# A change to a kernel

A Trainium2 kernel in Tile. Each change is traced through the code before it is run; then its result is given, and at the end why.

## The inputs

From the reference program:

~~~python
D_MODEL = 1024
BATCH = 1
SEQ = 4096
DEPTH = 1
CHUNK = 64
Q_BLOCK = 128
EPS = 1e-6
N_HEADS_A = 8
N_KV_A = 2
HEAD_DIM = 64
ROT_DIM = HEAD_DIM // 4
ROPE_THETA = 500000.0
N_IDX_HEADS = 8
IDX_DIM = 32
IDX_ROT_DIM = IDX_DIM // 4
TOPK_MAX = 256
WIDTH_A = N_HEADS_A * HEAD_DIM
POOL_WINDOWS = (2, 4, 8, 16)
N_POOL_GROUPS = 4
POOL_GROUP_DIM = 128
WIDTH_B = N_POOL_GROUPS * POOL_GROUP_DIM
N_BRANCHES = 2
SPLIT_SIZES = (
    WIDTH_A,
    N_KV_A * HEAD_DIM,
    N_KV_A * HEAD_DIM,
    N_IDX_HEADS * IDX_DIM,
    IDX_DIM,
    N_IDX_HEADS,
    WIDTH_A,
    WIDTH_B,
    WIDTH_B,
    N_BRANCHES * D_MODEL,
)
D_IN = int(sum(SPLIT_SIZES))
SPLIT_POINTS = [int(s) for s in np.cumsum(SPLIT_SIZES)[:-1]]
kernel_name = "hybrid_dsa_pool_gated_block"
_drawn_inputs = setup_inputs
def setup_inputs(seed: int = 0) -> dict:
    key = jax.random.key(seed)
    ks = jax.random.split(key, 13)
    f32 = jnp.float32
    x = jax.random.normal(ks[0], (BATCH, SEQ, D_MODEL), f32)
    offsets = jax.random.randint(ks[1], (BATCH, 1), 0, 100000, dtype=jnp.int32)
    positions = (jnp.arange(SEQ, dtype=jnp.int32)[None, :] + offsets).astype(jnp.int32)
    norm_g = 1.0 + 0.02 * jax.random.normal(ks[2], (DEPTH, D_MODEL), f32)
    w_in = jax.random.normal(ks[3], (DEPTH, D_MODEL, D_IN), f32) * D_MODEL ** -0.5
    merge_bias = 0.02 * jax.random.normal(ks[4], (DEPTH, N_BRANCHES, D_MODEL), f32)
    q_norm_g = 1.0 + 0.02 * jax.random.normal(ks[5], (DEPTH, HEAD_DIM), f32)
    k_norm_g = 1.0 + 0.02 * jax.random.normal(ks[6], (DEPTH, HEAD_DIM), f32)
    pool_w = jax.random.normal(ks[7], (DEPTH, N_POOL_GROUPS, POOL_GROUP_DIM, POOL_GROUP_DIM), f32) * POOL_GROUP_DIM ** -0.5
    pool_scale = 1.0 + 0.1 * jax.random.normal(ks[8], (DEPTH, WIDTH_B), f32)
    w_branch_a = jax.random.normal(ks[9], (DEPTH, WIDTH_A, D_MODEL), f32) * WIDTH_A ** -0.5
    w_branch_b = jax.random.normal(ks[10], (DEPTH, WIDTH_B, D_MODEL), f32) * WIDTH_B ** -0.5
    w_out = jax.random.normal(ks[11], (DEPTH, D_MODEL, D_MODEL), f32) * D_MODEL ** -0.5
    return {"x": x, "positions": positions, "norm_g": norm_g, "w_in": w_in,
            "merge_bias": merge_bias, "q_norm_g": q_norm_g, "k_norm_g": k_norm_g,
            "pool_w": pool_w, "pool_scale": pool_scale, "w_branch_a": w_branch_a,
            "w_branch_b": w_branch_b, "w_out": w_out}
def setup_inputs(seed=0):
    import zlib
    import numpy as np
    out = dict(_drawn_inputs(seed))
    spreads = {}
    factors = {'norm_g': 5.536, 'merge_bias': 8.0, 'q_norm_g': 8.0, 'k_norm_g': 8.0}
    for name, (base, spread) in spreads.items():
        noise = np.random.default_rng([zlib.crc32(name.encode()), seed]).standard_normal(out[name].shape)
        drawn = base * np.exp(spread * noise) if base else spread * noise
        out[name] = __import__('jax').numpy.asarray(drawn.astype(out[name].dtype))
    for name, factor in factors.items():
        out[name] = (out[name] * factor).astype(out[name].dtype)
    return out
~~~

## The kernel

This version passes the check below. Parts that the changes do not touch are left out, as marked.

~~~python
import math
from contextlib import ExitStack
from statistics import NormalDist
import numpy as np
import concourse.bass as bass
import concourse.tile as tile
from concourse import mybir
F32 = mybir.dt.float32
F32R = mybir.dt.float32r
BF = mybir.dt.bfloat16
I32 = mybir.dt.int32
U8 = mybir.dt.uint8
AF = mybir.ActivationFunctionType
OP = mybir.AluOpType
AX = mybir.AxisListType
PSUM = bass.MemoryType.PSUM
DRAM = bass.MemoryType.DRAM
S, D, P = 4096, 1024, 128
NB = S // P
KT = D // P
CH = 512
NCH = S // CH
EPS = 1e-6
C_Q, C_K, C_V, C_QI, C_KI, C_WI = 0, 512, 640, 768, 1024, 1056
C_ZA, C_U, C_ZB, C_GA, C_GB = 1064, 1576, 2088, 2600, 3624
NROW = 1064
INV_FREQ = [1.0, 0.1939227432012558, 0.03760603070259094, 0.007292664609849453,
            0.0014142135623842478, 0.00027424818836152554, 5.3182957344688475e-05,
            1.0313385246263351e-05,
            1.0, 0.03760603070259094, 0.0014142135623842478, 5.3182957344688475e-05]
# ... lines 31 to 36 stand in the diff
SGN = 1
WR = 2
WWAIT = 5
RL = 4
RLAG = 1
CHN = 4.0
SLK = 0.3
BKE = 2.0
BKA = 1.5
BKD = 3.0
PSS = 0.2
AHEAD = 0.03
def bc(ap, shape):
    return ap.to_broadcast(shape)
class K:
    def __init__(self, tc, a):
        self.tc, self.nc, self.a = tc, tc.nc, a
        self.es = ExitStack()
        self.cp = self.es.enter_context(tc.tile_pool(name="consts", reuse_waits="tile", bufs=1))
        self.dp = self.es.enter_context(tc.tile_pool(name="scratch", bufs=1, space=DRAM))
    def consts(self):
        nc, cp, a = self.nc, self.cp, self.a
        self.esi = ExitStack()
        ci = self.ci = self.esi.enter_context(self.tc.tile_pool(name="constsi", reuse_waits="tile", bufs=1))
        self.flag = cp.tile([P, NB], F32, name="flag")
        self.es1 = ExitStack()
        c1 = self.es1.enter_context(self.tc.tile_pool(name="consts1", reuse_waits="tile", bufs=1))
        ii = c1.tile([P, P], I32, name="ii")
        nc.gpsimd.iota(ii, pattern=[[1, P]], base=0, channel_multiplier=-1)
        self.ident = cp.tile([P, P], F32, name="ident")
        nc.vector.tensor_scalar(self.ident, ii, 0.0, None, op0=OP.is_equal)
        self.kis = ci.tile([P, S], F32R, name="kis")
        self.wi = ci.tile([P, NB, 8], F32, name="wi")
        self.qn2 = ci.tile([P, NB, 9], F32, name="qn2")
        self.cst = cp.tile([P, a["cst"].shape[1]], F32, name="cst")
# ... lines 72 to 74 left out
    def tables(self, pt):
        nc, a = self.nc, self.a
        with self.tc.tile_pool(name="prep", reuse_waits="tile", bufs=1) as sp:
            rows = sp.tile([28, P], F32, name="rows")
            nc.sync.dma_start(rows[0:8], a["norm_g"].rearrange("o (t p) -> (o t) p", p=P))
            nc.sync.dma_start(rows[8:24], a["merge_bias"].rearrange("o b (t p) -> (o b t) p", p=P))
            nc.sync.dma_start(rows[24:28], a["pool_scale"].rearrange("o (t p) -> (o t) p", p=P))
# ... lines 82 to 84 left out
            nc.sync.dma_start(gq[:, 0], bass.AP(tensor=a["q_norm_g"].tensor, offset=a["q_norm_g"].offset,
                                                ap=[[0, P], [1, 64]]))
            nc.sync.dma_start(gq[:, 1], bass.AP(tensor=a["k_norm_g"].tensor, offset=a["k_norm_g"].offset,
                                                ap=[[0, P], [1, 64]]))
            nc.sync.dma_start(self.cst, a["cst"])
            nc.vector.tensor_scalar(self.gqk[:, 0:8], bc(gq[:, 0:1], [P, 8, 64]), 0.125, None, op0=OP.mult)
            nc.vector.tensor_copy(self.gqk[:, 8:10], bc(gq[:, 1:2], [P, 2, 64]))
            pos_f = sp.tile([NB, P], F32, name="pos_f")
            nc.vector.tensor_copy(pos_f, pos_i)
            nc.tensor.transpose(pt[:, 0:28], rows, self.ident[:28, :28])
            nc.tensor.transpose(pt[:, 32:64], pos_f, self.ident[:NB, :NB])
            nc.vector.tensor_copy(self.col, pt[:, 0:28])
            pos = sp.tile([P, NB], F32, name="pos")
            nc.vector.tensor_copy(pos, pt[:, 32:64])
            sh = [P, NB, 12]
            ang = sp.tile(sh, F32, name="ang")
            nc.vector.tensor_tensor(ang, bc(pos[:, :, None], sh), bc(self.cst[:, None, 0:12], sh), op=OP.mult)
# ... lines 102 to 108 left out
            nc.vector.tensor_tensor(nl, n, nh, op=OP.subtract)
# ... lines 110 to 123 left out
    def rsqrt(self, pool, v, shape):
# ... lines 125 to 128 left out
        nc.vector.reciprocal(y, t)
# ... lines 130 to 133 left out
    def mm3(self, out, lh, ll, rh, rl, kt):
        nc = self.nc
        for k in range(kt):
            nc.tensor.matmul(out, lh(k), rh(k), start=(k == 0), stop=False)
            nc.tensor.matmul(out, lh(k), rl(k), start=False, stop=False)
            nc.tensor.matmul(out, ll(k), rh(k), start=False, stop=(k == kt - 1))
    def phase1(self):
        nc, tc, a = self.nc, self.tc, self.a
        self.rowD = self.dp.tile([S, NROW], F32, name="rowD")
# ... lines 143 to 145 left out
        with ExitStack() as es:
            sp = es.enter_context(tc.tile_pool(name="p1", reuse_waits="tile", bufs=2))
            esx = ExitStack()
            xp = esx.enter_context(tc.tile_pool(name="p1x", reuse_waits="tile", bufs=2, side="right"))
            wp = es.enter_context(tc.tile_pool(name="p1w", reuse_waits="tile", bufs=1))
            pp = es.enter_context(tc.tile_pool(name="p1ps", reuse_waits="tile", bufs=2, space=PSUM))
            X, H, M, R, W = {}, {}, {}, {}, {}
            gn = xp.tile([P, D], F32, name="gn", bufs=1)
            def ep():
                esx.close()
                self.esr = ExitStack()
                self.early = self.esr.enter_context(tc.tile_pool(name="a2e", reuse_waits="tile", bufs=2, side="right"))
# ... lines 158 to 161 left out
            def stats(t):
                rs = sp.tile([P, 1], F32, name="rs", bufs=3)
                sq = xp.tile([P, D], BF, name="sq")
                nc.scalar.activation(sq, X[t], AF.Square, accum_out=rs)
# ... lines 166 to 168 left out
            def transp(t, f):
# ... lines 170 to 172 left out
                pt = pp.tile([P, 4, P], F32, name="pt")
                for k in range(4):
                    c = (f * 4 + k) * P
                    nc.tensor.transpose(pt[:, k], X[t][:, c:c + P], self.ident)
                s = slice(f * 4, f * 4 + 4)
                nc.scalar.activation(h[:, s], pt, AF.Copy)
                nc.vector.tensor_tensor(l[:, s], pt, h[:, s].bitcast(F32), op=OP.subtract)
# ... lines 180 to 182 left out
            def project(t, key, c0=0, c1=None):
                if t not in M:
                    M[t] = (pp.tile([P, 1024], F32, name="ma"), pp.tile([P, 512], F32, name="mb"))
# ... lines 186 to 191 left out
            def evac(t):
                ma, mb = M.pop(t)
                r = sp.tile([P, NROW], F32, name="row", bufs=3)
                qk = ma[:, 0:640].rearrange("p (h d) -> p h d", d=64)
                sq = sp.tile([P, 10, 64], F32, name="sqk")
                nc.scalar.activation(sq, qk, AF.Square)
# ... lines 198 to 202 left out
                nc.vector.tensor_tensor(rq, qk, bc(ss[:, :, None], [P, 10, 64]), op=OP.mult)
                nc.scalar.activation(r[:, 640:768], ma[:, 640:768], AF.Copy)
                nc.scalar.activation(r[:, 768:NROW], mb[:, 0:296], AF.Copy)
                nc.gpsimd.tensor_tensor(rq, rq, self.gqk, op=OP.mult)
                ri = r[:, 768:1056].rearrange("p (h d) -> p h d", d=32)
                for v, h, half, o in ((rq, 10, 8, 0), (ri, 9, 4, 8)):
                    sh = [P, h, 2, half]
                    x12 = v[:, :, 0:2 * half].rearrange("p h (s e) -> p h s e", s=2)
                    mc = sp.tile(sh, F32, name=f"mc{half}")
                    ms = sp.tile(sh, F32, name=f"ms{half}")
                    cos = self.trig[:, t, None, None, o:o + half]
                    sin = self.trig[:, t, None, None, 12 + o:12 + o + half]
                    nc.gpsimd.tensor_tensor(mc, x12, bc(cos, sh), op=OP.mult)
                    nc.gpsimd.tensor_tensor(ms, x12, bc(sin, sh), op=OP.mult)
                    nc.gpsimd.tensor_tensor(x12[:, :, 0], mc[:, :, 0], ms[:, :, 1], op=OP.subtract)
                    nc.gpsimd.tensor_tensor(x12[:, :, 1], ms[:, :, 0], mc[:, :, 1], op=OP.add)
                nc.sync.dma_start(self.rowD[t * P:(t + 1) * P], r)
                R[t] = r
            def index_key(t):
                r = R.pop(t)
# ... lines 223 to 227 left out
                nc.gpsimd.tensor_copy(k4, bc(r[:, None, C_KI:C_KI + 32], [P, 4, 32]))
                pk = pp.tile([P, 4, P], F32, name="pt")
                nc.tensor.transpose(pk[:, 0], k4.rearrange("p r d -> p (r d)"), self.ident)
                ks = self.kis[:, t * P:(t + 1) * P]
                nc.scalar.activation(ks, pk[:, 0], AF.Copy)
                for p0 in (32, 96):
                    nc.vector.tensor_tensor(ks[p0:p0 + 32], pk[p0:p0 + 32, 0], ks[p0:p0 + 32].bitcast(F32),
                                            op=OP.subtract)
            def weights(key, c0, w):
# ... lines 237 to 240 left out
                for o in range(0, w, 128):
# ... lines 242 to 244 left out
                    todo.append((slice(o, e), raw[:, :, :e - o]))
                def part():
                    q, r = todo.pop(0)
                    nc.scalar.activation(hi[:, :, q], r, AF.Copy)
                    nc.vector.tensor_tensor(lo[:, :, q], r, hi[:, :, q].bitcast(F32), op=OP.subtract)
# ... lines 250 to 261 left out
            pg = pp.tile([P, 1024], F32, name="ma")
            for f in range(2):
                fs = slice(f * 512, f * 512 + 512)
                nc.tensor.matmul(pg[:, fs], one, grow[:, fs], start=True, stop=True)
            nc.scalar.activation(gn, pg, AF.Copy)
# ... lines 267 to 290 left out
            self.tables(pp.tile([P, 512], F32, name="pt"))
# ... lines 292 to 335 left out
    def split(self, pool, src, shape, name, bufs=2):
# ... lines 337 to 342 left out
    def guess(self, room, pc):
# ... lines 344 to 353 left out
        ks = take(1)
        nc.vector.tensor_reduce(ks, self.qn2[:, :, 8], axis=AX.X, op=OP.add)
        ones = take(P)
        nc.vector.memset(ones, 1.0 / (S * 32))
        nc.tensor.matmul(pc, ones, ks, start=True, stop=True)
# ... lines 359 to 375 left out
        nc.scalar.activation(sd, sd, AF.Sqrt, scale=m2)
        nc.vector.tensor_scalar(sd, sd, 1e-20, None, op0=OP.max)
        nc.vector.reciprocal(t, sd)
        for _ in range(3):
# ... lines 380 to 391 left out
    def phase_index(self):
# ... lines 393 to 398 left out
        es = ExitStack()
        sp = es.enter_context(tc.tile_pool(name="a2", reuse_waits="tile", bufs=2))
        rp = es.enter_context(tc.tile_pool(name="a2r", reuse_waits="tile", bufs=1))
        pp = es.enter_context(tc.tile_pool(name="a2ps", reuse_waits="tile", bufs=2, space=PSUM))
# ... lines 403 to 416 left out
        now = 0
        pend = []
        def later(n, f, *args):
            pend.append((now + n, f, args))
        def due():
            for x in [x for x in pend if x[0] <= now]:
                pend.remove(x)
                x[1](*x[2])
# ... lines 425 to 428 left out
        Q = {}
        def prep(b):
            q = sp.tile([P, 256], F32, name="qi")
            nc.sync.dma_start(q, self.rowD[b * P:(b + 1) * P, C_QI:C_QI + 256])
            t = sp.tile([P, 8, P], F32R, name="qT")
            yield
            q4 = [sp.tile([P, 4, 4, 32], F32, name="q4", bufs=2) for _ in range(2)]
            for f in range(2):
                nc.gpsimd.tensor_copy(q4[f], bc(q[:, f * P:(f + 1) * P].rearrange("p (h d) -> p h d", d=32)
                                                [:, :, None, :], [P, 4, 4, 32]))
                use("pool", 1.1)
            yield
            yield
            for f in range(2):
                yield
                pt = pp.tile([P, 4, P], F32, name="pt", bufs=1)
                for h in range(4):
                    nc.tensor.transpose(pt[:, h], q4[f][:, h].rearrange("p r d -> p (r d)"), self.ident)
                tp = use("pe", 0.44)
                yield
                sl = t[:, f * 4:f * 4 + 4]
                use("dve", 0.6, use("act", 0.48, tp) + 0.2)
                nc.scalar.activation(sl, pt, AF.Copy)
                v.tensor_tensor(sl[64:], pt[64:], sl[64:].bitcast(F32), op=OP.subtract)
            Q[b] = t
        def scores(b):
            L = P * (b + 1)
            acc = where[b]
            t = Q.pop(b)
            last = 8 * (-(-L // 1024))
            def piece(o, h):
                n = min(1024, L - o)
                ps = pp.tile([P, 1024], F32, name="ps")
# ... lines 462 to 464 left out
                tp = use("pe", n * 0.42e-3, ps_free[-2])
                me = len(ps_free)
                ps_free.append(tp + 1.2)
                def relu():
                    rl = sp.tile([P, 1024], F32, name="rl", bufs=RL)
# ... lines 470 to 504 left out
        def topk(g):
# ... lines 506 to 508 left out
            T = sp.tile([P, 8], F32, name="tk_t")[:, :n]
# ... lines 510 to 534 left out
            for i in range(7):
                SG = {}
                for j, b in enumerate(g):
                    L = P * (b + 1)
                    sg = SG[b] = sp.tile([P, S], mybir.dt.float8e4, name="sg", bufs=SGN)
                    for e, o in enumerate(range(0, L, EV)):
                        m = min(EV, L - o)
                        nc.scalar.activation(sg[:, o:o + m], where[b][:, o:o + m], AF.Sign, bias=T[:, j:j + 1],
                                             scale=-1.0, accum_out=s4[:, e, j:j + 1], saturate=False)
# ... lines 544 to 590 left out
        def finish(b, j, sg, T, ss):
            L = P * (b + 1)
            acc = where[b]
            n_p = -(-L // 1024)
# ... lines 595 to 600 left out
                z = sp.tile([P, 1024], F32, name="rl", bufs=RL)
# ... lines 602 to 607 left out
            sel = sp.tile([P, 4], F32, name="sel")
# ... lines 609 to 614 left out
            for p in range(n_p):
                o = p * 1024
                n = min(1024, L - o)
                bt = sp.tile([P, 1024], BF, name="bt", bufs=2)
# ... lines 619 to 636 left out
        def pool(c, g, pu, pz):
# ... lines 638 to 644 left out
            def sums():
                nc.gpsimd.tensor_copy(halo[g], u[:, w2:])
                use("pool", 0.2 + 0.62 * (g + 1))
                cur, lo, sh = u, 0, 1
                for i in range(g + 1):
                    nx = sp.tile([P, 16 + w2], F32, name=f"s{i % 2}", bufs=PB)
                    nc.gpsimd.tensor_tensor(nx[:, lo + sh:], cur[:, lo + sh:], cur[:, lo:16 + w2 - sh], op=OP.add)
                    cur, lo, sh = nx, lo + sh, sh * 2
                if c == 0:
                    nc.gpsimd.tensor_tensor(cur[:, 16:32], cur[:, 16:32], self.cst[:, 32 + 16 * g:48 + 16 * g],
                                            op=OP.mult)
                zs = sp.tile([P, w2], F32, name="zsm", bufs=3)
                v.tensor_tensor(zs, pz, sg, op=OP.mult)
                use("dve", 0.4)
                later(2, mean, cur, zs)
# ... lines 660 to 674 left out
            def mix(ph, pl, zs):
                pm = pp.tile([P, w2], F32, name="pd", bufs=3)
# ... lines 677 to 679 left out
            def scale(pm, zs):
# ... lines 681 to 724 left out
        def weight(s, m):
            def parts():
# ... lines 727 to 729 left out
                nc.scalar.activation(hi, raw, AF.Copy)
                use("act", 0.95)
                W[s, m] = (hi, lo)
                later(1, rest, raw, hi, lo)
            def rest(raw, hi, lo):
                nc.gpsimd.tensor_tensor(lo, raw, hi.bitcast(F32), op=OP.subtract)
# ... lines 736 to 738 left out
            later(1 if m < 2 else WWAIT, parts)
        def due_all():
            nonlocal now
            while pend:
                due()
                now += 1
        def load_b(pool, c):
            out = []
            for i in range(2):
                t = pool.tile([P, 4, CH], F32R, name=f"h{i}", bufs=1)
                nc.sync.dma_start(t.bitcast(F32), self.bD[i][:, :, c * CH:(c + 1) * CH].rearrange("k p n -> p k n"))
                out.append(t)
# ... lines 751 to 757 left out
        def project_b(s):
            G = []
            todo = [self.gD[8 + m, :, c * CH:(c + 1) * CH] for c in range(S // CH) for m in range(8)]
            for c in range(S // CH):
                if c + 1 < S // CH:
                    chunk(s, c + 1)
                bh, bl = H.pop((s, c))
                for m in range(8):
                    while len(G) < 3 and todo:
                        d = todo.pop(0)
                        G.append((d, sp.tile([P, CH], F32, name="sgm", bufs=SGB)))
                        nc.sync.dma_start(G[-1][1], d)
                    dst, gb = G.pop(0)
                    pd = pp.tile([P, CH], F32, name="pd", bufs=3)
                    wh, wl = (w[:, 4 * (m % 2):4 * (m % 2) + 4] for w in W[s, m // 2])
                    for k in range(4):
# ... lines 774 to 776 left out
                        if k == 1:
                            yield
# ... lines 779 to 782 left out
                    later(1, out)
                    yield
        def dense():
            for s, mine in enumerate(sweeps):
                if mine[0][0] == "y":
                    yield from project_b(s)
                    continue
                nxt = len(sweeps[s + 1]) if s + 1 < len(sweeps) else 0
                for c in range(S // w2):
                    if c + 1 < S // w2:
                        chunk(s, c + 1)
                    elif nxt:
                        chunk(s + 1, 0)
                    hh, hl = H.pop((s, c))
                    pu = None
                    for m, (kind, i) in enumerate(mine):
                        pd = pp.tile([P, w2], F32, name="pd", bufs=3)
                        wh, wl = W[s, m]
                        for k in range(KT):
# ... lines 802 to 805 left out
                            if k == 3:
                                yield
                        if kind == "u":
                            pu = pd
                        elif kind == "zb":
                            later(1, pool, c, i, pu, pd)
                        else:
                            later(1, gate, c, kind, i, pd)
                        if c == S // w2 - 1 and m < nxt:
                            weight(s + 1, m)
                        if c == S // w2 - 2 and m < 2 and nxt:
                            fetch(s + 1, m)
                        yield
        def slot(i):
            g = groups[i] if i < len(groups) else []
            q = groups[i - 1] if i > 0 else []
            L = sum(P * (b + 1) for b in g)
            n = sum(8 * -(-P * (b + 1) // 1024) for b in g)
            l = sum(P * (b + 1) for b in q)
            ve = n * 0.15 + L * 8 * 1.04e-3 + l * 3.2e-3 + (18 if q else 0) + 2 * len(q)
            sc = n * 0.05 + L * 8 * 0.834e-3 + 7 * (l * 0.834e-3 + 0.28 * evals(q)) + 1.0 * len(g)
# ... lines 827 to 832 left out
        slots = [slot(i) for i in range(len(groups) + 1)]
        total_t = sum(slots)
        di = dense()
        first = prep(order[0])
        for halves in range(8):
            now += 1
            due()
            next(di)
            next(first, None)
        self.guess(ring[:, RING - 1200:], pp.tile([P, w2], F32, name="pd", bufs=3)[:, 0:1])
        for _ in first:
            pass
        nxt = order[1:]
        ahead = iter(())
# ... lines 847 to 850 left out
        for i, t in enumerate(slots):
            chain = ahead
            ahead = topk(groups[i]) if i < len(groups) else None
            if ahead:
                next(ahead)
            wait = set(groups[i - 1]) if i > 0 else set()
            g = groups[i] if i < len(groups) else []
            total = sum(8 * (-(-P * (b + 1) // 1024)) for b in g)
            done = 0
            def walk():
                for b in g:
                    c = nxt.pop(0) if nxt else None
                    pr = prep(c) if c is not None else iter(())
                    n_s = 8 * (-(-P * (b + 1) // 1024))
                    d = 0
                    for j, _ in enumerate(scores(b)):
                        while d < 8 * (j + 1) / n_s:
                            next(pr, None)
                            d += 1
                        yield
            sc = walk()
            want = (max(rl_free), "act") if i > 0 else None
            while want or done < total:
                now += 1
                due()
                pe = clk["pe"]
                if wait <= ready:
                    while want and want[0] <= max(pe, clk[want[1]]) + SLK and clk[want[1]] <= pe + BKE:
                        want = next(chain, None)
                k = 0
                while done < total and k < 2 and ps_free[-2] <= clk["pe"] + PSS and clk["act"] <= pe + BKA and \
                        clk["dve"] <= pe + BKD and past + t * done / total <= total_t * (halves / 1024 + AHEAD):
                    done += 1
                    k += 1
                    next(sc)
                if next(di, 0) is None:
# ... lines 887 to 890 left out
            for _ in sc:
                pass
            past += t
        for _ in di:
            now += 1
            due()
        due_all()
        es.close()
        self.esr.close()
        self.phase_exact()
        self.esi.close()
    def phase_exact(self):
        nc, tc, a = self.nc, self.tc, self.a
        with ExitStack() as es:
            sp = es.enter_context(tc.tile_pool(name="x", reuse_waits="tile", bufs=1))
            pp = es.enter_context(tc.tile_pool(name="xps", reuse_waits="tile", bufs=1, space=PSUM))
            one = sp.tile([P, 1], F32, name="one")
            nc.vector.memset(one, 1.0)
            pc = pp.tile([1, NB], F32, name="pc")
            nc.tensor.matmul(pc, one, self.flag, start=True, stop=True)
            cnt = sp.tile([1, NB + 1], I32, name="cnt")
            tot = sp.tile([1, 1], F32, name="tot")
            nc.vector.tensor_reduce(tot, pc, axis=AX.X, op=OP.add)
            nc.vector.tensor_copy(cnt[:, 0:NB], pc)
            nc.vector.tensor_copy(cnt[:, NB:NB + 1], tot)
            total = nc.values_load(cnt[0:1, NB:NB + 1], min_val=0, max_val=S)
            with tc.If(total > 0):
                with tc.For_i(2, NB) as b:
                    nb = nc.values_load(cnt[0:1, bass.ds(b, 1)], min_val=0, max_val=P)
                    with tc.If(nb > 0):
                        self.exact_block(b)
    def exact_block(self, b):
        nc, tc, a = self.nc, self.tc, self.a
        v = nc.vector
        with ExitStack() as es:
            sp = es.enter_context(tc.tile_pool(name="xb", reuse_waits="tile", bufs=1))
            pp = es.enter_context(tc.tile_pool(name="xbps", reuse_waits="tile", bufs=1, space=PSUM))
            row = self.rowD.rearrange("(t p) c -> t p c", p=P)[bass.ds(b, 1)].rearrange("t p c -> (t p) c")
# ... lines 929 to 931 left out
            nc.sync.dma_start(lim, a["cst"][:, 96 + 7 * NB:96 + 8 * NB][:, bass.ds(b, 1)])
            q4 = sp.tile([P, 8, 4, 32], F32, name="q4")
            nc.gpsimd.tensor_copy(q4, bc(q[:, 0:256].rearrange("p (h d) -> p h d", d=32)[:, :, None, :], [P, 8, 4, 32]))
            t = sp.tile([P, 8, P], F32R, name="t")
            for f in range(2):
                pt = pp.tile([P, 4, P], F32, name="pt")
                for h in range(4):
                    nc.tensor.transpose(pt[:, h], q4[:, f * 4 + h].rearrange("p r d -> p (r d)"), self.ident)
                sl = t[:, f * 4:f * 4 + 4]
                nc.scalar.activation(sl, pt, AF.Copy)
                v.tensor_tensor(sl[64:], pt[64:], sl[64:].bitcast(F32), op=OP.subtract)
            acc = sp.tile([P, S], F32, name="acc")
            work = sp.tile([P, S], F32, name="work")
            for p in range(4):
# ... lines 946 to 949 left out
                v.tensor_scalar(acc[:, o:o + 1024], key, lim, -3e38, op0=OP.is_ge, op1=OP.mult)
                sm = sp.tile([P, 1024], F32, name="sm")
                for h in range(8):
                    ps = pp.tile([P, 1024], F32, name="ps", bufs=2)
                    for s in range(0, 1024, 512):
                        nc.tensor.matmul(ps[:, s:s + 512], t[:, h], self.kis[:, o + s:o + s + 512], start=True,
                                         stop=True)
                    rl = sp.tile([P, 1024], F32, name="rl", bufs=2)
                    nc.scalar.activation(rl, ps, AF.Relu)
                    w = q[:, C_WI - C_QI + h:C_WI - C_QI + h + 1]
                    if h == 0:
                        v.tensor_scalar(sm, rl, w, None, op0=OP.mult)
                    else:
                        v.scalar_tensor_tensor(sm, rl, w, sm, op0=OP.mult, op1=OP.add)
                v.tensor_tensor(acc[:, o:o + 1024], acc[:, o:o + 1024], sm, op=OP.add)
            v.tensor_copy(work, acc)
            m8 = sp.tile([P, 8], F32, name="m8")
            for _ in range(32):
                v.max(m8, work)
                v.match_replace(out=work, in_to_replace=m8, in_values=work, imm_value=-3.3e38)
            v.tensor_tensor(work, work, acc, op=OP.is_equal)
            bt = sp.tile([P, S], BF, name="bt")
            v.tensor_scalar(bt, work, -1e30, None, op0=OP.mult)
            nc.sync.dma_start(self.biasD[bass.ds(b, 1)].rearrange("t p c -> (t p) c"), bt)
    def phase_attention(self):
        nc, tc, a = self.nc, self.tc, self.a
        self.oD = self.dp.tile([4, P, S], F32, name="oD")
        es = ExitStack()
# ... lines 978 to 1114 stand in the diff
        es = ExitStack()
        sp = es.enter_context(tc.tile_pool(name="c", reuse_waits="tile", bufs=2))
        wp = es.enter_context(tc.tile_pool(name="cw", reuse_waits="tile", bufs=1))
        pp = es.enter_context(tc.tile_pool(name="cps", reuse_waits="tile", bufs=2, space=PSUM))
        v = nc.vector
        w2 = 2 * P
        A, Y = {}, {}
        def load(c):
            cs = slice(c * w2, (c + 1) * w2)
            A[c] = []
            for kk in range(4):
                o = sp.tile([P, w2], F32, name="o", bufs=3)
                nc.sync.dma_start(o, self.oD[kk, :, cs])
                z = sp.tile([P, w2], F32, name="z", bufs=3)
                nc.sync.dma_start(z, self.gD[16 + kk, :, cs])
                v.tensor_tensor(o, o, z, op=OP.mult)
                A[c].append(self.split(sp, o, [P, w2], "a", bufs=8))
        wa_h = wp.tile([P, 4, D], F32R, name="wah")
        wa_l = wp.tile([P, 4, D], F32R, name="wal")
        wo_h = wp.tile([P, KT, D], F32R, name="woh")
        wo_l = wp.tile([P, KT, D], F32R, name="wol")
        def put(h, l, k, rows):
            raw = sp.tile([P, D], F32, name="raw", bufs=4)
            for p0, r0, n, src in rows:
                nc.sync.dma_start(raw[p0:p0 + n], src[r0:r0 + n])
            nc.scalar.activation(h[:, k], raw, AF.Copy)
            v.tensor_tensor(l[:, k], raw, h[:, k].bitcast(F32), op=OP.subtract)
        def branch(c):
            cs = slice(c * w2, (c + 1) * w2)
            Y[c] = []
            for m in range(8):
# ... lines 1146 to 1149 left out
                ms = slice(m * P, (m + 1) * P)
                pa = pp.tile([P, w2], F32, name="pa", bufs=4)
# ... lines 1152 to 1155 left out
                Y[c].append(self.split(sp, ga, [P, w2], "y", bufs=17))
                yield
        def project(c):
            for t in range(2):
                rows = slice(c * w2 + t * P, c * w2 + (t + 1) * P)
                for f in range(2):
                    fs = slice(f * 512, f * 512 + 512)
                    x = sp.tile([P, 512], F32, name="x", bufs=3)
                    nc.sync.dma_start(x, a["x"][0, rows, fs])
                    po = pp.tile([P, 512], F32, name="po")
                    ts = slice(t * P, (t + 1) * P)
                    self.mm3(po, lambda k: Y[c][k][0][:, ts], lambda k: Y[c][k][1][:, ts], lambda k: wo_h[:, k, fs],
                             lambda k: wo_l[:, k, fs], KT)
                    v.tensor_tensor(x, po, x, op=OP.add)
                    nc.sync.dma_start(a["out"][0, rows, fs], x)
                    yield
        n_c = S // w2
        for kk in range(4):
            src = a["w_branch_a"][0]
            put(wa_h, wa_l, kk, [(0, kk * 64, 64, src), (64, 256 + kk * 64, 64, src)])
        load(0)
        for _ in branch(0):
            pass
        load(1)
        for k in range(KT):
            put(wo_h, wo_l, k, [(0, k * P, P, a["w_out"][0])])
        for c in range(n_c):
            b = branch(c + 1) if c + 1 < n_c else iter(())
            if c + 2 < n_c:
                load(c + 2)
            next(b, None)
            for _ in project(c):
                next(b, None)
# ... lines 1189 to 1195 stand in the diff
    for g in range(4):
        w = 2 << g
        c[:, 32 + 16 * g:48 + 16 * g] = [w / min(t + 1, w) for t in range(16)]
    nd = NormalDist()
    target = 252.5
    for b in range(2, NB):
        for half in range(2):
            n = P * b + 64 * (half + 1)
            z = nd.inv_cdf(1 - target / n)
            v = (z - 0.08, (z * z - 1) / 6, z / 3, (target / n) / nd.pdf(z), P * (b + 1) / 2 + target,
# ... lines 1206 to 1211 stand in the diff
def kernel(x, positions, norm_g, w_in, merge_bias, q_norm_g, k_norm_g, pool_w, pool_scale,
           w_branch_a, w_branch_b, w_out):
    import concourse.bacc as bacc
    from concourse.bass_utils import run_bass_kernel_spmd
    values = (x, positions, norm_g, w_in, merge_bias, q_norm_g, k_norm_g, pool_w, pool_scale,
              w_branch_a, w_branch_b, w_out)
    arrays = {n: np.ascontiguousarray(v) for n, v in zip(NAMES, values)}
    arrays["cst"] = cst_array()
    nc = bacc.Bacc("TRN2", target_bir_lowering=False, num_devices=1)
    a = {n: nc.dram_tensor(n, v.shape, mybir.dt.from_np(v.dtype), kind="ExternalInput").ap()
         for n, v in arrays.items()}
    a["out"] = nc.dram_tensor("out", x.shape, F32, kind="ExternalOutput").ap()
    with tile.TileContext(nc) as tc:
        k = K(tc, a)
        with k.es:
            k.consts()
            k.phase1()
            k.phase_index()
            k.phase_attention()
            k.phase_out()
    r = run_bass_kernel_spmd(nc, [arrays], core_ids=[0])
    return r.results[0]["out"]
~~~

## The check

Each version is built for the chip and then run in the instruction-level simulator with its race detector on. The run must end, and the outputs must be finite and agree with the reference within bounds. A version can fail by a data race, a semaphore race, a deadlock, NaN or inf, wrong values, a read of memory that it has not written, or a refusal by the build. The simulator fills memory that was never written with NaN and refuses most reads of bytes that still belong to an earlier tile. Tile gives a tile its slot at its first write; tiles of one tag take their slots in the order in which the code first writes them, while other ready work may be reordered; a deadlock over slots is found when the kernel is built. The race detector takes semaphore waits and drains, with what follows from them, as order. Queue order serves between TensorE's matmuls and transposes, except in the row-tile case below; on another engine it does not order a compute instruction's write after an earlier compute instruction's read, whatever the distance. It also counts as data races, when nothing orders them, two engines on one PSUM bank and 32-partition quadrant, reads included; two matmuls from different row tiles of one tiling mode into one bank and quadrant; and two Pool instructions in which different Q7 cores both read or both write the same 16 partitions, the cores being counted from each operand's start partition. A wait on an engine's compute instruction covers its earlier compute instructions. Most reads of SBUF or PSUM bytes last written under another tensor's name are refused, padding included.

## Change 1, to the kernel above

~~~diff
--- before.py
+++ after.py
@@ -31,6 +31,19 @@
 TWO_PI = (6.28125, 0.0019350051879882812, 3.019813448190689e-07, 1.0253376606378076e-11)
 MAGIC = 12582912.0
 LAG = 2
+SB = 3
+TB = 6
+FL = 4
+FB = 0
+FD = 4
+FE = 2
+AL = 4
+AP = 6
+AD = 10
+SPD = 1
+QB = 3
+BB = 2
+BTL = 5
 EV = 2048
 PB = 1
 SGB = 4
@@ -978,137 +991,229 @@
         sp = es.enter_context(tc.tile_pool(name="b", reuse_waits="tile", bufs=2))
         rp = es.enter_context(tc.tile_pool(name="br", reuse_waits="tile", bufs=1))
         pp = es.enter_context(tc.tile_pool(name="bps", reuse_waits="tile", bufs=1, space=PSUM))
-        ks = [rp.tile([P, S], F32R, name=f"ks{g}") for g in range(2)]
+        es.enter_context(tc.manual_schedule())
+        v, act, pe = nc.vector, nc.scalar, nc.tensor
+        ks = rp.tile([P, 2, S], F32R, name="ks")
+        k2 = rp.tile([P, 2, S], F32R, name="k2")
         vv = rp.tile([P, NB, 128], F32, name="vv")
-        v = nc.vector
-        Q, BI, ST = {}, {}, {}
-        def prep(b):
+        id4 = rp.tile([P, 4, P], BF, name="id4")
+        v.tensor_copy(id4, bc(self.ident[:, None, :], [P, 4, P]))
+        ones = rp.tile([P, 64], F32, name="ones")
+        v.memset(ones, 1.0)
+        sel = self.cst[:, 96 + 8 * NB:96 + 8 * NB + 4]
+        units = [(b, half) for b in range(NB) for half in range(2)]
+        flat = [(u, kt) for u, (b, _) in enumerate(units) for kt in range(b + 1)]
+        L_, Q, BI, BT, MX, T, ACC, PV = {}, {}, {}, {}, {}, {}, {}, {}
+        pend = []
+        step = 0
+        def st():
+            return pp.tile([P, 4, P], F32, name="st", bufs=SB)
+        def later(n, f, *args):
+            pend.append((step + n, f, args))
+        def due():
+            for x in [x for x in pend if x[0] <= step]:
+                pend.remove(x)
+                x[1](*x[2])
+        def load(b):
             rows = slice(b * P, (b + 1) * P)
             L = P * (b + 1)
-            bt = sp.tile([P, S], BF, name="bias")
+            qk = sp.tile([P, 640], F32, name="qk")
+            nc.sync.dma_start(qk, self.rowD[rows, 0:640])
+            nc.sync.dma_start(vv[:, b], self.rowD[rows, C_V:C_V + 128])
+            bt = sp.tile([P, S], BF, name="bias", bufs=BB)
             if b < 2:
                 nc.gpsimd.memset(bt[:, :L], 0.0)
                 nc.gpsimd.memset(bt[0:64, L - 64:L], -1e30)
             else:
                 nc.sync.dma_start(bt[:, :L], self.biasD[b, :, :L])
             BI[b] = bt
-            qk = sp.tile([P, 640], F32, name="qk")
-            nc.sync.dma_start(qk, self.rowD[rows, 0:640])
-            nc.sync.dma_start(vv[:, b], self.rowD[rows, C_V:C_V + 128])
             q2 = sp.tile([P, 10, 2, 64], F32, name="q2", bufs=1)
             nc.gpsimd.tensor_copy(q2, bc(qk.rearrange("p (h d) -> p h d", d=64)[:, :, None, :], [P, 10, 2, 64]))
-            pt = pp.tile([P, 4, P], F32, name="pt", bufs=3)
+            L_[b] = q2
+        def prep(b):
+            rows = slice(b * P, (b + 1) * P)
+            q2 = L_.pop(b)
+            pt = st()
             for g in range(2):
-                nc.tensor.transpose(pt[:, g], q2[:, 8 + g].rearrange("p r d -> p (r d)"), self.ident)
-            for g in range(2):
-                kt = ks[g][:, rows]
-                nc.scalar.activation(kt, pt[:, g], AF.Copy)
-                v.tensor_tensor(kt[64:], pt[64:, g], kt[64:].bitcast(F32), op=OP.subtract)
-            qh = sp.tile([P, 8, P], F32R, name="qh")
-            ql = sp.tile([P, 8, P], F32R, name="ql")
+                pe.transpose(pt[:, g], q2[:, 8 + g].rearrange("p r d -> p (r d)"), self.ident)
+            kt = ks[:, :, rows]
+            act.activation(kt, pt[:, 0:2], AF.Copy)
+            act.activation(k2[0:64, :, rows], pt[0:64, 0:2], AF.Copy)
+            act.activation(k2[64:68, :, rows], bc(sel[64:68, 0:2][:, :, None], [4, 2, P]), AF.Copy)
+            v.tensor_tensor(kt[64:], pt[64:, 0:2], kt[64:].bitcast(F32), op=OP.subtract)
+            qh = sp.tile([P, 8, P], F32R, name="qh", bufs=QB)
+            ql = sp.tile([P, 8, P], F32R, name="ql", bufs=QB)
+            Q[b] = (qh, ql)
             for f in range(2):
-                pt = pp.tile([P, 4, P], F32, name="pt", bufs=3)
+                pt = st()
                 for h in range(4):
-                    nc.tensor.transpose(pt[:, h], q2[:, f * 4 + h].rearrange("p r d -> p (r d)"), self.ident)
+                    pe.transpose(pt[:, h], q2[:, f * 4 + h].rearrange("p r d -> p (r d)"), self.ident)
                 sl = slice(f * 4, f * 4 + 4)
-                nc.scalar.activation(qh[:, sl], pt, AF.Copy)
-                v.tensor_tensor(ql[:, sl], pt, qh[:, sl].bitcast(F32), op=OP.subtract)
-            Q[b] = (qh, ql)
-        def logits(b, half):
+                act.activation(qh[:, sl], pt, AF.Copy)
+                v.tensor_tensor(ql[0:64, sl], pt[0:64], qh[0:64, sl].bitcast(F32), op=OP.subtract)
+        def flip(b, k0):
+            if k0 == 0:
+                BT[b] = sp.tile([P, NB, P], BF, name="bT")
+            n = min(FL, b + 1 - k0)
+            pt = st().rearrange("p j q -> p (j q)").bitcast(BF).rearrange("p (k q) -> p k q", q=P)
+            for i in range(n):
+                pe.transpose(pt[:, i], BI[b][:, (k0 + i) * P:(k0 + i + 1) * P], id4[:, 0])
+            act.activation(BT[b][:, k0:k0 + n], pt[:, 0:n], AF.Copy)
+        def maxima(u):
+            b, half = units[u]
             L = P * (b + 1)
-            qh, ql = Q[b]
-            heads = (2 * half, 2 * half + 1, 4 + 2 * half, 5 + 2 * half)
-            tiles = {}
-            rl = sp.tile([P, 4], F32, name="rl")
-            for j, h in enumerate(heads):
+            qh = Q[b][0]
+            mf = sp.tile([P, 4], F32, name="mf", bufs=8)
+            n_c = -(-L // 1024)
+            for j in range(4):
+                h = 2 * half + j % 2 + 4 * (j // 2)
                 mx = sp.tile([P, 4], F32, name="mx", bufs=4)
-                ll = sp.tile([P, 4], F32, name="ll", bufs=4)
-                n_c = -(-L // 1024)
                 for c in range(n_c):
                     o = c * 1024
                     n = min(1024, L - o)
                     ps = pp.tile([P, 1024], F32, name="ps", bufs=2)
                     for s in range(0, n, 512):
                         e = min(n, s + 512)
-                        kk = ks[h // 4][:, o + s:o + e]
-                        nc.tensor.matmul(ps[:, s:e], qh[:, h], kk, start=True, stop=False)
-                        nc.tensor.matmul(ps[:, s:e], ql[:, h], kk, start=False, stop=True)
-                    if c % 2 == 0:
-                        tiles[j, c // 2] = sp.tile([P, 2048], F32, name="S", bufs=12)
-                    st = tiles[j, c // 2]
-                    q = (c % 2) * 1024
-                    v.tensor_tensor_reduce(out=st[:, q:q + n], in0=ps[:, :n], in1=BI[b][:, o:o + n], scale=1.0,
+                        pe.matmul(ps[:, s:e], qh[:, h], ks[:, j // 2, o + s:o + e], start=True, stop=True)
+                    jk = sp.tile([P, 1024], BF, name="jk")
+                    v.tensor_tensor_reduce(out=jk[:, :n], in0=ps[:, :n], in1=BI[b][:, o:o + n], scale=1.0,
                                            scalar=-3e38 if c == 0 else mx[:, c - 1:c], op0=OP.add, op1=OP.max,
-                                           accum_out=mx[:, c:c + 1])
-                    yield n * 0.85e-3
-                v.tensor_scalar(mx[:, n_c - 1:n_c], mx[:, n_c - 1:n_c], -1.0, None, op0=OP.mult)
-                n_p = -(-L // 2048)
-                for p in range(n_p):
-                    n = min(2048, L - p * 2048)
-                    st = tiles[j, p]
-                    nc.scalar.activation(st[:, :n], st[:, :n], AF.Exp, bias=mx[:, n_c - 1:n_c],
-                                         accum_out=ll[:, p:p + 1])
-                if n_p == 2:
-                    v.tensor_tensor(ll[:, 0:1], ll[:, 0:1], ll[:, 1:2], op=OP.add)
-                v.reciprocal(rl[:, j:j + 1], ll[:, 0:1])
-            ST[b, half] = (tiles, rl)
-        cnt = [0]
-        def values(b, half):
-            tiles, rl = ST.pop((b, half))
-            pv = pp.tile([P, 2 * P], F32, name="pv")
-            late = []
-            for kt in range(b + 1 + LAG):
-                if kt <= b:
-                    o = (kt % 16) * P
-                    pt = pp.tile([P, 4, P], F32, name="pt", bufs=3)
-                    for j in range(4):
-                        nc.tensor.transpose(pt[:, j], tiles[j, kt // 16][:, o:o + P], self.ident)
-                    tt = sp.tile([P, 4, P], F32, name="tt", bufs=4)
-                    cnt[0] += 5
-                    if cnt[0] >= 8:
-                        cnt[0] -= 8
-                        nc.scalar.activation(tt, pt, AF.Copy)
-                    else:
-                        v.tensor_copy(tt, pt)
-                    late.append((kt, tt))
-                    yield 0.5
-                if len(late) > (LAG if kt <= b else 0):
-                    k, tp = late.pop(0)
-                    for g in range(2):
-                        nc.tensor.matmul(pv[64 * g:64 * g + 64], vv[:, k, 64 * g:64 * g + 64], tp[:, 2 * g:2 * g + 2],
-                                         start=(k == 0), stop=(k == b))
-                    yield 0.41
-            pr = pp.tile([P, 4, P], F32, name="pt", bufs=3)
+                                           accum_out=mf[:, j:j + 1] if c == n_c - 1 else mx[:, c:c + 1])
+                    yield (j * L + o + n) / (4 * L)
+            MX[u] = mf
+        def spread(u):
+            b, half = units[u]
+            pm = st()
+            pe.matmul(pm[64:68, 0], MX.pop(u), self.ident, start=True, stop=True)
+            ql = Q[b][1].rearrange("p (g h) q -> p g h q", g=2)
+            for i in range(2):
+                act.activation(ql[64:68, :, 2 * half + i], bc(pm[64:68, 0:1], [4, 2, P]), AF.Copy,
+                               scale=sel[64:68, 2 + i:3 + i])
+        def logits(u, kt):
+            b, half = units[u]
+            qh, ql = Q[b]
+            o = slice(kt * P, (kt + 1) * P)
+            s = st()
+            on = (kt + 1) * FB // 16 > kt * FB // 16
+            for g in range(2):
+                hs = slice(4 * g + 2 * half, 4 * g + 2 * half + 2)
+                out = s[:, 2 * g:2 * g + 2]
+                pe.matmul(out, ks[:, g, o], qh[:, hs], start=True, stop=False)
+                pe.matmul(out, k2[0:68, g, o], ql[0:68, hs], start=False, stop=not on)
+            mask = bc(BT[b][:, kt:kt + 1], [P, 4, P])
+            if kt % 2 == 0:
+                T[u, kt // 2] = sp.tile([P, 2, 4, P], F32, name="tt", bufs=TB)
+            t = T[u, kt // 2][:, kt % 2]
+            if on:
+                pe.matmul(s, id4[:, 0], mask, start=False, stop=True)
+                act.activation(t, s, AF.Exp)
+            else:
+                v.tensor_tensor(t, s, mask, op=OP.add)
+                act.activation(t, t, AF.Exp)
+            p = kt // 2
+            if kt % 2 == 1 and p > 0:
+                if p == 1:
+                    ACC[u] = sp.tile([P, 2, 4, P], F32, name="acc")
+                first = T[u, 0] if p == 1 else ACC[u]
+                nc.gpsimd.tensor_tensor(ACC[u], first, T[u, p], op=OP.add)
+        def values(u, kt):
+            b, half = units[u]
+            if kt == 0:
+                PV[u] = pp.tile([P, 2, P], F32, name="pv")
+            pv = PV[u]
+            t = T[u, kt // 2][:, kt % 2]
+            for g in range(2):
+                pe.matmul(pv[64 * g:64 * g + 64], vv[:, kt, 64 * g:64 * g + 64], t[:, 2 * g:2 * g + 2],
+                          start=(kt == 0), stop=(kt == b))
+            if kt == b:
+                ov = sp.tile([P, 2, P], F32, name="ov", bufs=8)
+                act.activation(ov, pv, AF.Copy)
+                del PV[u]
+                later(FD if b > 2 else 1, sums, u, ov)
+        def sums(u, ov):
+            b, half = units[u]
+            n = b + 1
+            parts = []
+            if n >= 4:
+                parts += [ACC[u][:, 0], ACC[u][:, 1]]
+            elif n >= 2:
+                parts += [T[u, 0][:, 0], T[u, 0][:, 1]]
+            if n % 2:
+                parts.append(T[u, n // 2][:, 0])
+            ps = st()
+            for i, x in enumerate(parts):
+                for g in range(2):
+                    pe.matmul(ps[64 * g:64 * g + 64, 0:2], ones, x[:, 2 * g:2 * g + 2], start=(i == 0),
+                              stop=(i == len(parts) - 1))
+            sm = sp.tile([P, 2, P], F32, name="sm")
+            act.activation(sm, ps[:, 0:2], AF.Copy)
+            for p in range((n + 1) // 2):
+                del T[u, p]
+            ACC.pop(u, None)
+            later(FE, inverse, u, ov, sm)
+        def inverse(u, ov, sm):
+            pt = st()
+            for i in range(2):
+                pe.transpose(pt[:, i], sm[:, i], self.ident)
+            rl = sp.tile([P, 2, 2], F32, name="rl")
+            v.reciprocal(rl, pt[:, 0:2].rearrange("p i (g d) -> p i g d", g=2)[:, :, :, 0])
             r4 = sp.tile([P, 2, 2, 64], F32, name="r4")
-            nc.gpsimd.tensor_copy(r4, bc(rl.rearrange("p (g i) -> p i g", g=2)[:, :, :, None], [P, 2, 2, 64]))
+            act.activation(r4, bc(rl[:, :, :, None], [P, 2, 2, 64]), AF.Copy)
+            later(FE, close, u, ov, r4)
+        def close(u, ov, r4):
+            b, half = units[u]
+            pt = st()
             for i in range(2):
-                nc.tensor.transpose(pr[:, i], r4[:, i].rearrange("p g d -> p (g d)"), self.ident)
-            rr = sp.tile([P, 2, P], F32, name="rr")
-            nc.scalar.activation(rr, pr[:, 0:2], AF.Copy)
-            ot = sp.tile([P, 2, P], F32, name="ot")
-            v.tensor_tensor(ot, pv.rearrange("p (i q) -> p i q", i=2), rr, op=OP.mult)
+                pe.transpose(pt[:, i], r4[:, i].rearrange("p g d -> p (g d)"), self.ident)
+            v.tensor_tensor(ov, pt[:, 0:2], ov, op=OP.mult)
             for i in range(2):
-                nc.sync.dma_start(self.oD[2 * half + i, :, b * P:(b + 1) * P], ot[:, i])
-        units = [(b, half) for b in range(NB) for half in range(2)]
-        prep(0)
-        for _ in logits(0, 0):
-            pass
-        for i, (b, half) in enumerate(units):
-            nxt = units[i + 1] if i + 1 < len(units) else None
-            if half == 0 and b + 1 < NB:
-                prep(b + 1)
-            gen = logits(*nxt) if nxt else iter(())
-            tot = 4 * P * (nxt[0] + 1) * 0.85e-3 if nxt else 1
-            done, have = 0.0, 0.0
-            for w in values(b, half):
-                done += w
-                while have < tot * done / (0.91 * (b + 1)):
-                    x = next(gen, None)
-                    if x is None:
-                        break
-                    have += x
-            for _ in gen:
-                pass
+                nc.sync.dma_start(self.oD[2 * half + i, :, b * P:(b + 1) * P], ov[:, i])
+        flips = [(sum(2 * (x + 1) for x in range(b)) + k0, b, k0) for b in range(NB) for k0 in range(0, b + 1, FL)]
+        state = {"u": -1, "f": 1.0, "gen": None, "load": 0, "prep": 0, "flip": []}
+        def loaded(b):
+            while state["load"] <= min(b, NB - 1):
+                x = state["load"] - BB
+                if x >= 0 and (flips and flips[0][1] <= x or state["u"] + state["f"] < 2 * x + 2):
+                    break
+                load(state["load"])
+                state["load"] += 1
+        def ahead(i):
+            now = units[flat[max(i, 0)][0]][0]
+            u = flat[min(i + AL + AP, len(flat) - 1)][0]
+            b = min(units[min(u + 1, len(units) - 1)][0], now + QB - 1)
+            loaded(b)
+            while state["prep"] <= b and state["prep"] < state["load"]:
+                prep(state["prep"])
+                state["prep"] += 1
+            u = flat[min(i + AL + AP + AD, len(flat) - 1)][0]
+            loaded(min(units[min(u + 1, len(units) - 1)][0], state["prep"]))
+        def reach(i):
+            if i >= len(flat):
+                goal = len(units)
+            else:
+                u, kt = flat[i]
+                goal = u + 1 + (kt + 1) / (units[u][0] + 1)
+            while state["u"] + state["f"] < goal - 1e-9 and not (state["u"] == len(units) - 1 and state["f"] >= 1):
+                if state["f"] >= 1:
+                    state["u"] += 1
+                    state["f"] = 0.0
+                    state["gen"] = maxima(state["u"])
+                state["f"] = next(state["gen"])
+                if state["f"] >= 1:
+                    next(state["gen"], None)
+                    later(SPD, spread, state["u"])
+        n = len(flat)
+        for step in range(-AL, n + LAG + FD + 2 * FE + 1):
+            if step < n:
+                ahead(step)
+                reach(step + AL)
+            while flips and flips[0][0] <= step + BTL:
+                flip(*flips.pop(0)[1:])
+            due()
+            if 0 <= step < n:
+                logits(*flat[step])
+            if 0 <= step - LAG < n:
+                values(*flat[step - LAG])
         es.close()
     def phase_out(self):
         nc, tc, a = self.nc, self.tc, self.a
@@ -1189,7 +1294,7 @@
                 next(b, None)
         es.close()
 def cst_array():
-    c = np.zeros((P, 96 + 8 * NB), np.float32)
+    c = np.zeros((P, 100 + 8 * NB), np.float32)
     c[:, 0:12] = np.array(INV_FREQ, np.float32)
     c[:, 12:21] = np.arange(9)
     c[:, 21:30] = np.arange(9) - 1
@@ -1206,6 +1311,9 @@
                  P * (b + 1) / 2 - target, -2.0 ** -100 * (1 + (n + 1) * 2.0 ** -23), n)
             for i, x in enumerate(v):
                 c[64 * half:64 * half + 64, 96 + NB * i + b] = x
+    for j in range(4):
+        c[64 + j, 96 + 8 * NB + j // 2] = 1
+        c[64 + j, 98 + 8 * NB + j % 2] = -1
     return c
 NAMES = ("x", "positions", "norm_g", "w_in", "merge_bias", "q_norm_g", "k_norm_g", "pool_w", "pool_scale",
          "w_branch_a", "w_branch_b", "w_out")
~~~

### Trace

1. Hunks in order.
 - Constants: SB=3, TB=6, FL=4, FB=0, AL=4, QB=3, BB=2, BTL=5 and others.
 - Attention: enters `tc.manual_schedule()`. Adds `k2`, `id4`, `ones`, `sel` and tags `bT`, `mf`, `jk`, `acc`, `ov`, `sm`. PSUM tags become `st`(3), `ps`(2), `pv`(1). Logits are now computed keys by queries, and the `S` tiles go.
 - `cst_array`: four more columns, nonzero only on partitions 64..67.

2. PSUM space. `st` is 4·128·4 = 2048 B, one bank, times 3. `ps` is 4096 B, two banks, times 2. `pv` is one bank. 3+4+1 = 8, exactly full.

3. SBUF in bytes. New:
 - `ks` 32768, `k2` 32768, `vv` 16384, `id4` 1024, `ones` 256: 83200.
 - `qk` 5120, `bias` 16384, `q2` 5120, `qh` 12288, `ql` 12288, `bT` 16384, `jk` 4096, `tt` 24576, `acc` 8192, `ov` 8192, `sm` 2048, `r4` 2048: 116736.
 - Total 199936, plus about 450 of small tiles.
 - Old: 32768+16384+16384+5120+5120+8192+8192+98304+8192+6144 = 204800 plus small tiles. `cst` grows by 16 B. The new total is below the passing one.

4. Is the subtraction of the maximum wired to the right heads? `mf[:, j]` is head `2*half + j%2 + 4*(j//2)`. `pm[64:68, 0]` receives mf transposed: row 64+j, query along free. `cst` gives sel[64+j, j//2]=1 and sel[64+j, 2+j%2]=-1. `k2[64+j, g]` is 1 for j//2==g, and `ql[64+j, g, 2*half+i]` is -max_j for j%2==i. For (g,i) only j=2g+i survives, which is head 4g+2half+i. It matches `hs`.

5. Numerics. `ks` has k-high on 0..63 and k-low on 64..127. With `qh` on both halves the first matmul gives qh·k. The second gives q-low·k-high minus the maximum. Only low·low is lost. The maximum comes from qh alone and is rounded on its way into `ql`. The same value enters numerator and denominator, so it cancels, and exp stays near or below 1. `jk` in bf16 could at most perturb the maximum, which is harmless for the same reason.

6. Are `k2[0:68]` and `ql[0:68]` all written? `prep` writes k2[0:64], k2[64:68] and ql[0:64]. `spread` writes ql[64:68] for this half's four heads. Step -4: `reach(0)` has goal 2, so units 0 and 1 finish and are spread at -3, before `logits` at 0 and 1. In the middle, unit u+1 finishes at last(u)-4, is spread at last(u)-3, and is read at last(u)+1. Partitions 68 and up are not read. Start partitions 0 and 64 are legal for these spans.

7. Accumulation flags. In `logits`, g=0 does start then accumulate and finishes before g=1's start clears the bank's bits; FB=0 makes `on` always false. The two matmuls (K=128 and K=68) both start at row 0. In `pv` and in `sums` the groups lie in different quadrants. The Trainium skill's PSUM page makes those zero regions independent.

8. Mask. `flip` views an `st` bank as bf16 [P,8,128] and transposes into aligned pairs, as the PSUM page requires for two-byte transposes. BT[b][key, kt, query] agrees with `s`. `flip(b,k0)` runs at start_b+k0-5, five steps before its first read.

9. Sums. n=1: T0[:,0]. n=2: both halves of T0. n=3: T0 and T1[:,0]. n=4: ACC=T0+T1. n=5: ACC and T2[:,0]. n=32: ACC holds all 16 pairs. Each key tile is counted once. `inverse` takes column d=0 of each group after the transpose, and `close` restores (g d) by query. `oD` indexing is unchanged.

10. Slots for `tt`, first writes by step: u0 0, u1 1, u2 2, u3 4, u4 6/8, u5 9/11, u6 12/14, u7 16/18, u8 20/22/24. Last reads by `sums`: u0 3, u1 4, u2 6, u3 8, u4 11, u5 14. The seventh tile (step 9) follows step 3, the tenth (14) follows 8, the eleventh (16) follows 11, and the thirteenth (20) follows 14. Later odd tails are released at last+6, with at most four new tiles between. `acc`: u+2 writes at last(u)+n+4 ≥ last+8, after `sums` at last+6. `sm`: written 3,4,6,8 and read 5,6,8,10. `r4`: written 5,6,8,10 and read 7,8,10,12. All close.

11. `Q`: `prep(now+2)` takes the slot of now-1, whose logits are already emitted. `bias`: `loaded` breaks until flips and maxima of b-2 are emitted, and load(2) comes at -3. load(3) comes at step 0, before flip(3) at 7.

12. `q2` has bufs=1, yet at step -4 `loaded(2)` calls `load(0)` and `load(1)` before `prep(0)`. Does Pool's copy for block 1 hang? It needs the TensorE transposes of `prep(0)`, written later but on another queue. Those need q2(0), `ident` and `st`, with ACT and DVE evacuating. Nothing among them needs Pool's blocked copy. With per-engine order there is no cycle.

13. `bT` has two slots. `flip(2,0)` has start 6 ≤ 1+5, so it runs at step 1, ahead of `logits(1,0)`, which still reads BT[0]. ACT's copy therefore needs DVE's later add. That add needs matmuls into another `st` slot. The tile three back is spread(3)'s `pm`, whose ACT reads come before the flip copy. The `ql` rows were spread at -3, and the `tt` slot is fresh. No part needs ACT beyond the stuck copy, so again no cycle. For b=3, flip at 7 follows the last BT[1] read at 5. Only a strictly global allocation order would refuse steps 12 and 13; the printed lines do not show that meaning of `manual_schedule`.

14. End of run: last values n+1, sums n+5, inverse n+7, close n+9. The loop reaches n+10, so nothing pending is lost. `ov` with 8 slots covers a life of 8 steps at one tile per unit. `pv` is copied out before the next unit's first matmul is written.

15. Forecast: no value, range or space fault was found. The riskiest accesses are the `q2` and `bT` first writes placed before the old tile's last reader. They close by cross-engine independence if only per-engine order is fixed; otherwise the build would report a deadlock. A pass is the more likely outcome.

Verdict before the run: it passes the check (chance of passing: 66 in 100).

### Result

The version passed the check.

## Why change 1 passed

A near version deadlocked:

~~~text
DeadlockException: Deadlock detected!
Tile bias_30184 (needed by I-30185, InstDMACopy from kernel.py::1026) is waiting for a slot of tag 'bias' (without tag= or offset=, a tile's tag is its name) of pool 'b' (bufs=2); all of that tag's slots are held by bias_30123, bias_30154.
Tile qh_30290 (needed by I-30297, InstActivation from kernel.py::1050) is waiting for a slot of tag 'qh' (without tag= or offset=, a tile's tag is its name) of pool 'b' (bufs=3); all of that tag's slots are held by qh_30104, qh_30135, qh_30165.
[cut]
~~~

From that version to this one (the hunks that bear on the fault; 6 others are left out):

~~~diff
--- before.py
+++ after.py
@@ -42,4 +42,6 @@
 AD = 10
 SPD = 1
+QB = 3
+BB = 2
 BTL = 5
 EV = 2048
@@ -1167,20 +1169,23 @@
             for i in range(2):
                 nc.sync.dma_start(self.oD[2 * half + i, :, b * P:(b + 1) * P], ov[:, i])
+        flips = [(sum(2 * (x + 1) for x in range(b)) + k0, b, k0) for b in range(NB) for k0 in range(0, b + 1, FL)]
         state = {"u": -1, "f": 1.0, "gen": None, "load": 0, "prep": 0, "flip": []}
-        def ahead(i):
-            j = min(i + AL + AP, len(flat) - 1)
-            u, kt = flat[j]
-            for b in range(state["prep"], min(NB, units[min(u + 1, len(units) - 1)][0] + 1)):
-                while state["load"] <= b:
-                    load(state["load"])
-                    state["load"] += 1
-                prep(b)
-                state["prep"] += 1
-            j = min(i + AL + AP + AD, len(flat) - 1)
-            u, kt = flat[j]
-            nb = units[min(u + 1, len(units) - 1)][0]
-            while state["load"] <= min(nb, state["prep"]):
+        def loaded(b):
+            while state["load"] <= min(b, NB - 1):
+                x = state["load"] - BB
+                if x >= 0 and (flips and flips[0][1] <= x or state["u"] + state["f"] < 2 * x + 2):
+                    break
                 load(state["load"])
                 state["load"] += 1
+        def ahead(i):
+            now = units[flat[max(i, 0)][0]][0]
+            u = flat[min(i + AL + AP, len(flat) - 1)][0]
+            b = min(units[min(u + 1, len(units) - 1)][0], now + QB - 1)
+            loaded(b)
+            while state["prep"] <= b and state["prep"] < state["load"]:
+                prep(state["prep"])
+                state["prep"] += 1
+            u = flat[min(i + AL + AP + AD, len(flat) - 1)][0]
+            loaded(min(units[min(u + 1, len(units) - 1)][0], state["prep"]))
         def reach(i):
             if i >= len(flat):
~~~

The easiest break is a first write queued ahead of the reads that free its slot. In the near version `ahead(-1)` reaches `flat[9]`, so `prep(3)` is emitted. Its fourth `qh` needs block 0's slot, last read by `logits` at step 1. The blocked ACT copy leaves both query `st` tiles unread. DVE queues `prep(3)`'s `ql` subtraction before the rest of unit 3's maxima, so block 1's bias is never freed and the last two `ps` tiles of unit 3 stay unread. TensorE then waits for a `ps` slot at unit 4's first maxima matmul at step 0, which is queued before `spread(3)`, `logits(0,0)` and the `logits(1,0)` that would free block 0's `qh`. The message's `qh_30290` and `bias_30184` fit this. `qh_30104` is numbered before `bias_30123`, so the waiting bias is likely block 3's, emitted at step -4.

The passing version caps preparation with `now + QB - 1`. At step -1 that gives 2, and `prep(3)` runs at step 2, after the last read of block 0's `qh`. `loaded` holds bias 3 until flip 1 and maxima 2 and 3 are emitted, so it loads at step 0. The rule comes from the message and Tile's build: a slot wait must not block the queues its release needs. The `TB`, `mf`, `ov` and `later` edits alone were not run. The near deadlock gives no program for a chip.

The trace in hindsight. Step 11 decided it: the `qh` cap and the `bias` gate are the lines missing from the near version, and its load(2) at -3 and load(3) at step 0 recount correctly. Step 8 is false in one case: "runs at start_b+k0-5, five steps before its first read". The loop starts at -4, so `flip(0,0)` runs at -4, four steps before its read at 0. This is harmless. Steps 12 and 13 left open a strictly global allocation order in `manual_schedule`, which rested on unseen builder behaviour. The pass settles that the early `q2` and `bT` writes build. The space sums, the `tt` schedule and the end of the run recount correctly.

To carry over. When a hand-ordered schedule prefetches tiles, compare for each tag the step of the first write that reuses a slot with the step of the old tile's last read. If the write comes first, follow every engine queue it blocks, including the PSUM slots left unread.
